# A change to a kernel

A Trainium2 kernel in Tile. Each change is traced through the code before it is run; then its result is given, and at the end why.

## The inputs

From the reference program:

~~~python
D_MODEL = 1024
BATCH = 1
SEQ = 512
DEPTH = 4
N_MIXERS = 3
RMS_EPS = 1e-6
LN_EPS = 1e-5
CONV_WIDTH = 3
SGU_CHUNK = 128
SGU_HALF = 2 * D_MODEL
SGU_GROUPS = 8
SGU_GROUP_DIM = SGU_HALF // SGU_GROUPS
RET_HEADS = 4
RET_QK_DIM = D_MODEL // RET_HEADS
RET_V_DIM = 2 * D_MODEL // RET_HEADS
RET_CHUNK = 128
ROPE_BASE = 10000.0
D_FF = -(-8 * D_MODEL // (3 * 256)) * 256
N_CONV = (DEPTH + 2) // 3
N_SGU = (DEPTH + 1) // 3
N_RET = DEPTH // 3
kernel_name = "hybrid_conv_sgu_retention_trunk"
_drawn_inputs = setup_inputs
def setup_inputs(seed: int = 0) -> dict:
    key = jax.random.key(seed)
    ks = jax.random.split(key, 20)
    f32 = jnp.float32
    nrm = lambda k, shape, scale: jax.random.normal(k, shape, f32) * scale
    D = D_MODEL
    return {
        "x": nrm(ks[0], (BATCH, SEQ, D), 1.0),
        "norm_mix_g": 1.0 + nrm(ks[1], (DEPTH, D), 0.01),
        "norm_ffn_g": 1.0 + nrm(ks[2], (DEPTH, D), 0.01),
        "final_norm_g": 1.0 + nrm(ks[3], (D,), 0.01),
        "conv_w_in": nrm(ks[4], (N_CONV, D, 3 * D), D ** -0.5),
        "conv_w": nrm(ks[5], (N_CONV, CONV_WIDTH, D), CONV_WIDTH ** -0.5),
        "conv_w_out": nrm(ks[6], (N_CONV, D, D), D ** -0.5),
        "sgu_w_in": nrm(ks[7], (N_SGU, D, 2 * SGU_HALF), D ** -0.5),
        "sgu_ln_g": 1.0 + nrm(ks[8], (N_SGU, SGU_HALF), 0.01),
        "sgu_ln_b": nrm(ks[9], (N_SGU, SGU_HALF), 0.01),
        "sgu_w_s": nrm(ks[10], (N_SGU, SGU_GROUPS, SGU_CHUNK, SGU_CHUNK), SGU_CHUNK ** -0.5),
        "sgu_b_s": 1.0 + nrm(ks[11], (N_SGU, SGU_GROUPS, SGU_CHUNK), 0.1),
        "sgu_w_out": nrm(ks[12], (N_SGU, SGU_HALF, D), SGU_HALF ** -0.5),
        "ret_w_in": nrm(ks[13], (N_RET, D, 6 * D), D ** -0.5),
        "ret_w_out": nrm(ks[14], (N_RET, 2 * D, D), (2 * D) ** -0.5),
        "ffn_w_gate": nrm(ks[15], (DEPTH, D, D_FF), D ** -0.5),
        "ffn_w_up": nrm(ks[16], (DEPTH, D, D_FF), D ** -0.5),
        "ffn_w_down": nrm(ks[17], (DEPTH, D_FF, D), D_FF ** -0.5),
    }
def setup_inputs(seed=0):
    import zlib
    import numpy as np
    out = dict(_drawn_inputs(seed))
    spreads = {}
    factors = {'norm_ffn_g': 4.336,
     'final_norm_g': 36.062,
     'sgu_ln_g': 64.0,
     'sgu_ln_b': 64.0,
     'sgu_b_s': 7.499}
    for name, (base, spread) in spreads.items():
        noise = np.random.default_rng([zlib.crc32(name.encode()), seed]).standard_normal(out[name].shape)
        drawn = base * np.exp(spread * noise) if base else spread * noise
        out[name] = __import__('jax').numpy.asarray(drawn.astype(out[name].dtype))
    for name, factor in factors.items():
        out[name] = (out[name] * factor).astype(out[name].dtype)
    return out
~~~

## The kernel

This version passes the check below.

~~~python
import math
from contextlib import ExitStack, contextmanager
from functools import partial
import numpy as np
import concourse.bacc as bacc
import concourse.bass as bass
import concourse.tile as tile
from concourse import mybir
from concourse.bass_utils import run_bass_kernel_spmd
F32 = mybir.dt.float32
F32R = mybir.dt.float32r
AF = mybir.ActivationFunctionType
ALU = mybir.AluOpType
PSUM = bass.MemoryType.PSUM
P = 128
D = 1024
T = 512
DEPTH = 4
NB = D // P
NT = T // P
FF = 2816
NF = FF // P
H = T // 2
FF_PARTS = ((0, 2), (2, 5), (5, 8), (8, 11))
SGU = 2048
GROUPS = 8
HEADS = 4
QK = 256
VD = 512
RMS_EPS = 1e-6
LN_EPS = 1e-5
AHEAD = 2
class Kernel:
    def __init__(self, ctx, tc, a):
        self.tc, self.nc, self.a = tc, tc.nc, a
        pool = lambda name, bufs, **kw: ctx.enter_context(tc.tile_pool(name=name, bufs=bufs, **kw))
        self.const = pool("const", 1)
        self.xp = pool("xp", 1)
        self.opp = pool("opp", 16)
        self.raw = pool("raw", 4)
        self.wp = pool("wp", 4)
        self.tmp = pool("tmp", 3)
        self.mcp = pool("mcp", 4)
        self.small = pool("small", 1)
        self.mm = pool("mm", 6, space=PSUM)
        self.aux = pool("aux", 2, space=PSUM)
        self.chunks, self.ready, self.next = [], {}, 0
        self.late = None
    @contextmanager
    def dense(self):
        with (
            self.tc.tile_pool(name="w7", bufs=4, reuse_waits="tile") as self.w7,
            self.tc.tile_pool(name="sums", bufs=2, reuse_waits="tile") as self.sums,
            self.tc.tile_pool(name="hid", bufs=6, reuse_waits="tile") as self.hid,
            self.tc.tile_pool(name="rp", bufs=1, reuse_waits="tile") as self.rp,
        ):
            yield
    @contextmanager
    def mixed(self):
        with self.tc.tile_pool(name="blk", bufs=30, reuse_waits="tile") as self.blk:
            yield
    def block(self, name, dt=F32):
        return self.blk.tile([P, T], dt, tag="blk", name=name)
    def pair(self, name, dt=F32R):
        return self.opp.tile([P, 2 * T], dt, tag="op", name=name)
    def temp(self, name, width=2 * T):
        return self.tmp.tile([P, width], F32, tag="tmp", name=name)
    def acc(self, name):
        return self.mm.tile([P, T], F32, tag="mm", name=name)
    def plan(self, src, nk, width):
        self.chunks.append((src, nk, width))
    def plan7(self, src):
        self.chunks.append((src, 0, 0))
    def prepare(self, i):
        nc = self.nc
        src, nk, width = self.chunks[i]
        if nk == 0:
            return self.prepare7(i)
        n = nk * width
        raw = self.raw.tile([P, n], F32, tag="raw", name=f"raw{i}")
        nc.sync.dma_start(raw, src)
        h = self.wp.tile([P, n], F32R, tag="h", name=f"wh{i}")
        nc.scalar.copy(h, raw)
        l = self.wp.tile([P, n], F32R, tag="l", name=f"wl{i}")
        nc.vector.tensor_sub(l, raw, h.bitcast(F32))
        return (h.rearrange("p (k m) -> p k m", k=nk), l.rearrange("p (k m) -> p k m", k=nk))
    def prepare7(self, i):
        nc = self.nc
        src = self.chunks[i][0]
        out = [[] for _ in range(8)]
        for half in range(2):
            raw = self.raw.tile([P, NB // 4, 4, P], F32, tag="raw", name=f"raw{i}{half}")
            nc.sync.dma_start(raw, src[half])
            sums = self.sums.tile([P, NB // 4, 4, P], F32, tag="sums", name=f"sums{i}{half}")
            a11, a12, a22, a21 = (raw[:, :, j] for j in range(4))
            s1, s2, s3, s4 = (sums[:, :, j] for j in range(4))
            nc.gpsimd.tensor_add(s1, a21, a22)
            nc.gpsimd.tensor_sub(s2, s1, a11)
            nc.gpsimd.tensor_sub(s4, a12, s2)
            nc.vector.tensor_sub(s3, a11, a21)
            for x, n, first, pool in ((raw, 3, 0, self.w7), (sums, 4, 3, self.wp)):
                h, l = (pool.tile([P, NB // 4, n, P], F32R, tag=part, name=f"w{part}{i}{half}{n}") for part in "hl")
                self.split(x[:, :, :n], h, l)
                for j in range(n):
                    out[first + j] += [(h[:, k, j], l[:, k, j]) for k in range(NB // 4)]
        return out
    def weights(self):
        i = self.next
        for j in range(i, min(i + AHEAD, len(self.chunks))):
            if j not in self.ready and (self.chunks[j][1] or self.chunks[i][1] == 0 or j == i):
                self.ready[j] = self.prepare(j)
        self.next += 1
        return self.ready.pop(i)
    def split(self, src, h, l):
        self.nc.scalar.copy(h, src)
        self.nc.vector.tensor_sub(l, src, h.bitcast(F32))
    def split_block(self, src, name):
        h, l = self.block(name + "h", F32R), self.block(name + "l", F32R)
        self.split(src, h, l)
        return h, l
    def product(self, ps, terms, first=True, last=True, more=False):
        nc = self.nc
        seq = []
        for lh, ll, rh, rl in terms[:-1]:
            seq += [(lh, rh), (lh, rl)]
        seq += [(ll, rh) for lh, ll, rh, rl in terms[:-1]]
        lh, ll, rh, rl = terms[-1]
        seq += [(lh, rh), (lh, rl), (ll, rh)]
        for i, (x, y) in enumerate(seq):
            nc.tensor.matmul(
                ps, x, y, start=first and i == 0, stop=last and i == len(seq) - 1, skip_group_check=more
            )
    def columns(self, name, acts):
        ps = self.acc(name)
        nk = 0
        while nk < len(acts):
            h, l = self.weights()
            n = h.shape[1]
            self.product(
                ps,
                [(h[:, k], l[:, k], acts[nk + k][0], acts[nk + k][1]) for k in range(n)],
                nk == 0,
                nk + n == len(acts),
            )
            nk += n
        return ps
    def columns7(self, name, then):
        nc = self.nc
        w = self.weights()
        c1, c5, c2 = (self.acc(name + n)[:, :H] for n in "152")
        m1, u2, u3, m5 = (self.mcp.tile([P, H], F32, tag="mc", name=name + "m") for i in range(4))
        xs, xt = self.xs, self.xt
        def part(ps, slot, op, at, first):
            at = slice(at * H, (at + 1) * H)
            self.product(
                ps,
                [(*w[slot][k], o[0][:, at], o[1][:, at]) for k, o in enumerate(op)],
                first,
                more=not first,
            )
        y = self.temp(name + "y")
        part(c1, 0, xs, 1, True)
        nc.scalar.copy(m1, c1)
        part(c5, 3, xt, 0, True)
        nc.scalar.copy(m5, c5)
        self.finish()
        part(c1, 4, xt, 1, False)
        nc.scalar.copy(u2, c1)
        part(c2, 1, xs, 3, True)
        nc.vector.tensor_add(y[:, H : 2 * H], c2, m1)
        part(c5, 6, xs, 2, False)
        nc.vector.tensor_add(y[:, :H], c5, u2)
        part(c1, 5, xt, 2, False)
        nc.scalar.copy(u3, c1)
        nc.vector.tensor_add(y[:, 2 * H : 3 * H], m5, u3)
        def end():
            part(c1, 2, xt, 3, False)
            then(y, c1)
        self.late = end
    def finish(self):
        end, self.late = self.late, None
        if end:
            end()
    def rows(self, name, acts):
        out = [self.acc(f"{name}{c}") for c in range(NT)]
        nk = 0
        while nk < len(acts):
            h, l = self.weights()
            n = h.shape[1]
            for c in range(NT):
                t = slice(c * P, (c + 1) * P)
                self.product(
                    out[c],
                    [(acts[nk + k][0][:, t], acts[nk + k][1][:, t], h[:, k], l[:, k]) for k in range(n)],
                    nk == 0,
                    nk + n == len(acts),
                )
            nk += n
        return out
    def squares(self, src):
        nc = self.nc
        sq = self.temp("sq")
        nc.scalar.activation(sq, src, AF.Square)
        if self.sum is None:
            self.sum = self.small.tile([P, T], F32, tag="sum", name="sum", bufs=1)
            nc.gpsimd.tensor_scalar_add(sq[:, T:], sq[:, T:], RMS_EPS * D / P)
            nc.gpsimd.tensor_add(self.sum, sq[:, :T], sq[:, T:])
        else:
            nc.gpsimd.tensor_add(self.sum, self.sum, sq[:, :T])
            nc.gpsimd.tensor_add(self.sum, self.sum, sq[:, T:])
    def rsqrt(self, ps, out, t):
        nc = self.nc
        nc.scalar.sqrt(out, ps)
        nc.vector.reciprocal(out, out)
        nc.vector.tensor_mul(t, out, out)
        nc.vector.scalar_tensor_tensor(t, t, -0.5, ps, ALU.mult, ALU.mult)
        nc.vector.scalar_tensor_tensor(out, t, 1.5, out, ALU.add, ALU.mult)
    def scale_of(self, total, mean, r, t, parts=1):
        ps = self.aux.tile([P, T], F32, tag="aux", name="scale")
        self.nc.tensor.matmul(ps, mean, total, start=True, stop=True)
        for i in range(parts):
            s = slice(i * T // parts, (i + 1) * T // parts)
            self.rsqrt(ps[:, s], r[:, s], t[:, s])
        return r
    def scale_twice(self):
        r = self.rp.tile([P, 2 * T], F32, tag="r", name="r")
        self.scale_of(self.sum, self.mean_d, r[:, :T], r[:, T:])
        self.nc.scalar.copy(r[:, T:], r[:, :T])
        return r
    def scale_of_tokens(self, total, name):
        nc = self.nc
        ps = self.aux.tile([P, NT], F32, tag="aux", name=name + "ps")
        for c in range(NT):
            nc.tensor.matmul(ps[:, c : c + 1], total[:, c * P : (c + 1) * P], self.mean_d[:, :1], start=True, stop=True)
        r = self.small.tile([P, NT], F32, tag="rtok", name=name)
        t = self.small.tile([P, NT], F32, tag="rt", name=name + "t")
        self.rsqrt(ps, r, t)
        return r
    def operand(self, k, g, seven):
        nc = self.nc
        x = self.x[k]
        h, l = self.pair(f"xh{k}"), self.pair(f"xl{k}")
        gm = lambda b: self.gain[:, g * NB + 2 * k + b : g * NB + 2 * k + b + 1]
        self.xs[k] = (h, l)
        if not seven:
            for b in range(2):
                s = slice(b * T, (b + 1) * T)
                nc.scalar.mul(h[:, s], x[:, s], gm(b))
                nc.vector.scalar_tensor_tensor(l[:, s], x[:, s], gm(b), h[:, s].bitcast(F32), ALU.mult, ALU.subtract)
            return
        xg, xt = self.temp("xg"), self.temp("xt")
        for b in range(2):
            nc.scalar.mul(xg[:, b * T : (b + 1) * T], x[:, b * T : (b + 1) * T], gm(b))
        q = lambda t, i: t[:, i * H : (i + 1) * H]
        b12, b11, b22, b21 = (q(xg, i) for i in range(4))
        t1, t2, t3, t4 = (q(xt, i) for i in range(4))
        nc.vector.tensor_sub(t1, b12, b11)
        nc.gpsimd.tensor_sub(t2, b22, t1)
        nc.vector.tensor_sub(t3, b22, b12)
        nc.gpsimd.tensor_sub(t4, b21, t2)
        self.split(xg, h, l)
        th, tl = self.pair(f"th{k}"), self.pair(f"tl{k}")
        self.split(xt, th, tl)
        self.xt[k] = (th, tl)
    def blocks(self):
        return [(h[:, s], l[:, s]) for h, l in self.xs for s in (slice(0, T), slice(T, 2 * T))]
    def leave(self, acts, g, seven=False, final=True):
        nc = self.nc
        if final:
            self.xs, self.xt, self.sum = [None] * (NB // 2), [None] * (NB // 2), None
        self.finish()
        for m in range(NB):
            ps = self.columns("out", acts)
            x = self.x[m // 2]
            s = slice(m % 2 * T, (m % 2 + 1) * T)
            nc.vector.tensor_add(x[:, s], ps, x[:, s])
            if final and m % 2:
                if g is not None:
                    self.operand(m // 2, g, seven)
                self.squares(x)
    def times(self, out, y, c, f):
        nc = self.nc
        n = 3 * H
        nc.vector.tensor_mul(out[:, :n], y[:, :n], f[:, :n])
        nc.vector.tensor_mul(out[:, n:], c, f[:, n:])
    def ffn(self, i, g, seven):
        nc = self.nc
        self.r = None
        for lo, hi in FF_PARTS:
            hid = []
            gate = []
            def gated(y, c):
                if self.r is None:
                    self.r = self.scale_twice()
                self.times(y, y, c, self.r)
                nc.scalar.activation(y, y, AF.Silu)
                nc.vector.tensor_mul(y, y, self.r)
                gate.append(y)
            def upped(y, c):
                self.times(y, y, c, gate.pop())
                h = self.hid.tile([P, 2 * T], F32R, tag="hid", name="hidh")
                l = self.hid.tile([P, 2 * T], F32R, tag="hid", name="hidl")
                self.split(y, h, l)
                hid.extend([(h[:, :T], l[:, :T]), (h[:, T:], l[:, T:])])
            for m in range(lo, hi):
                self.columns7("pg", gated)
                self.columns7("pu", upped)
            self.leave(hid, g, seven, hi == NF // 2)
    def conv(self, j, g, seven):
        nc = self.nc
        self.r = None
        cw = self.conv_w
        for half in range(2):
            acts, got = [], []
            def kept(y, c):
                got.append((y, c))
                if len(got) == 1 and self.r:
                    scaled()
            def scaled():
                (y, c) = got[0]
                self.times(y, y, c, self.r)
                nc.gpsimd.tensor_mul(y, y, self.r)
            def mixed(m, yb, cb):
                if self.r is None:
                    self.r = self.scale_twice()
                    scaled()
                r = self.r
                (yc, _), (yz, cz) = got
                got.clear()
                tap = lambda b, k: cw[:, (j * NB + 2 * m + b) * 3 + k : (j * NB + 2 * m + b) * 3 + k + 1]
                self.times(yc, yz, cz, yc)
                o = yz
                for b in range(2):
                    s = b * T
                    nc.scalar.mul(o[:, s : s + T], yc[:, s : s + T], tap(b, 2))
                    for k in (1, 0):
                        d = 2 - k
                        nc.vector.scalar_tensor_tensor(
                            o[:, s + d : s + T], yc[:, s : s + T - d], tap(b, k), o[:, s + d : s + T], ALU.mult, ALU.add
                        )
                nc.gpsimd.tensor_mul(o, o, r)
                self.times(yb, yb, cb, o)
                h = self.hid.tile([P, 2 * T], F32R, tag="hid", name="yh")
                l = self.hid.tile([P, 2 * T], F32R, tag="hid", name="yl")
                self.split(yb, h, l)
                acts.extend([(h[:, :T], l[:, :T]), (h[:, T:], l[:, T:])])
            for m in range(half * NB // 4, (half + 1) * NB // 4):
                self.columns7("pc", kept)
                self.columns7("pz", kept)
                self.columns7("pb", partial(mixed, m))
            self.leave(acts, g, seven, half == 1)
    def sgu(self, j, g, seven):
        nc, a = self.nc, self.a
        cg = SGU // T
        acts = self.blocks()
        v, rt = [], None
        stats = self.small.tile([P, NT, cg, 6], F32, tag="stats", name="stats")
        for q in range(cg):
            ps = self.rows("pv", acts)
            if rt is None:
                rt = self.scale_of_tokens(self.sum, "rt")
                r = self.scale_of(self.sum, self.mean_d, self.block("r"), self.temp("rs", T))
            v.append([])
            for c in range(NT):
                if c % 2 == 0:
                    two = self.pair("v", F32)
                t = two[:, c % 2 * T : (c % 2 + 1) * T]
                nc.scalar.activation(t, ps[c], AF.Gelu, scale=rt[:, c : c + 1])
                nc.vector.bn_stats(stats[:, c, q], t)
                v[q].append(t)
        mv = self.small.tile([P, NT, 2], F32, tag="mv", name="mv")
        for c in range(NT):
            nc.vector.bn_aggr(mv[:, c], stats[:, c])
        rstd = self.small.tile([P, NT], F32, tag="rstd", name="rstd")
        t = self.small.tile([P, NT], F32, tag="rt", name="rstdt")
        nc.vector.tensor_scalar(mv[:, :, 1], mv[:, :, 1], LN_EPS, None, ALU.add)
        self.rsqrt(mv[:, :, 1], rstd, t)
        for q in range(cg):
            gb = self.temp("gb")
            lg, lb = gb[:, :T], gb[:, T:]
            s = slice(q * T, (q + 1) * T)
            nc.sync.dma_start(lg, a["sgu_ln_g"][j, s].partition_broadcast(P))
            nc.sync.dma_start(lb, a["sgu_ln_b"][j, s].partition_broadcast(P))
            for c in range(NT):
                t = v[q][c]
                nc.vector.tensor_scalar(t, t, mv[:, c, 0:1], rstd[:, c : c + 1], ALU.subtract, ALU.mult)
                nc.gpsimd.tensor_mul(t, t, lg)
                nc.gpsimd.tensor_add(t, t, lb)
        ws, bs = [], []
        for k in range(2):
            w = self.block("ws")
            w4 = w.rearrange("p (g t) -> p g t", t=P)
            nc.sync.dma_start(w4, a["sgu_w_s"][j, :, 4 * k : 4 * k + 4, :])
            nc.gpsimd.affine_select(
                w4, w4, pattern=[[0, 4], [1, P]], compare_op=ALU.is_ge, fill=0.0, base=0, channel_multiplier=-1
            )
            ws.append(w)
            b = self.block("bs")
            nc.sync.dma_start(b, a["sgu_b_s"][j].rearrange("g t -> (g t)")[k * T : (k + 1) * T].partition_broadcast(P))
            bs.append(b)
        for half in range(2):
            us = []
            for m in range(half * NB, half * NB + NB):
                ps = self.columns("pu", acts)
                u = self.temp("u", T)
                nc.vector.tensor_mul(u, ps, r)
                nc.scalar.activation(u, u, AF.Gelu)
                grp = m * P // (SGU // GROUPS)
                at = slice((grp % 4) * P, (grp % 4 + 1) * P)
                col = slice((m % 4) * P, (m % 4 + 1) * P)
                ps = self.acc("ps")
                for c in range(NT):
                    nc.tensor.matmul(
                        ps[:, c * P : (c + 1) * P], v[m // 4][c][:, col], ws[grp // 4][:, at], start=True, stop=True
                    )
                s = self.temp("s", T)
                nc.vector.tensor_add(
                    s.rearrange("p (c t) -> p c t", c=NT),
                    ps.rearrange("p (c t) -> p c t", c=NT),
                    bs[grp // 4][:, at].unsqueeze(1).broadcast_to([P, NT, P]),
                )
                nc.vector.tensor_mul(s, s, u)
                us.append(self.split_block(s, "us"))
            self.leave(us, g, seven, half == 1)
    def retention(self, j, g, seven):
        nc, a = self.nc, self.a
        acts = self.blocks()
        cs = self.pair("cs", F32)
        cos, sin = cs[:, :T], cs[:, T:]
        rr = self.pair("rr", F32)
        nc.sync.dma_start(cos, a["cos"])
        nc.sync.dma_start(sin, a["sin"])
        mean_v = self.block("mean_v")[:, :P]
        nc.gpsimd.memset(mean_v, 1.0 / VD)
        r = rt = None
        y = None
        for hd in range(HEADS):
            rot = []
            for which in ("q", "k"):
                p1 = self.columns(which + "1", acts)
                if r is None:
                    r = self.scale_of(self.sum, self.mean_d, rr[:, :T], rr[:, T:])
                    rt = self.scale_of_tokens(self.sum, "rt")
                    nc.vector.tensor_mul(cos, cos, r)
                    nc.vector.tensor_mul(sin, sin, r)
                p2 = self.columns(which + "2", acts)
                t13, t24 = self.pair("t13", F32), self.temp("t24")
                t1, t3, t2, t4 = t13[:, :T], t13[:, T:], t24[:, :T], t24[:, T:]
                nc.vector.tensor_mul(t1, p1, cos)
                nc.vector.tensor_mul(t2, p2, sin)
                nc.vector.tensor_sub(t1, t1, t2)
                nc.vector.tensor_mul(t3, p2, cos)
                nc.vector.tensor_mul(t4, p1, sin)
                nc.vector.tensor_add(t3, t3, t4)
                h, l = self.pair(which + "h"), self.pair(which + "l")
                self.split(t13, h, l)
                rot.append([(t13[:, s], h[:, s], l[:, s]) for s in (slice(0, T), slice(T, 2 * T))])
            q, k = rot
            pv = self.rows("pv", acts)
            v = []
            for c in range(NT):
                t = self.block("v") if c == NT - 1 else self.temp("v", T)
                nc.scalar.mul(t, pv[c], rt[:, c : c + 1])
                v.append(t if c == NT - 1 else self.split_block(t, "v"))
            dec = self.block("dec")
            nc.sync.dma_start(dec, a["decay"][hd])
            sc = []
            for c in range(NT):
                n = T - c * P
                ps = self.acc("ps")
                key, qry = slice(c * P, (c + 1) * P), slice(c * P, T)
                if c < NT - 1:
                    self.product(
                        ps[:, :n],
                        [(k[b][1][:, key], k[b][2][:, key], q[b][1][:, qry], q[b][2][:, qry]) for b in range(2)],
                    )
                    t = self.temp("s", T)
                else:
                    for b in range(2):
                        nc.tensor.matmul(ps[:, :n], k[b][0][:, key], q[b][0][:, qry], start=b == 0, stop=b == 1)
                    t = self.block("s")
                nc.vector.tensor_mul(t[:, :n], ps[:, :n], dec[:, :n])
                if c < NT - 1:
                    h, l = self.block("sh", F32R), self.block("sl", F32R)
                    nc.scalar.copy(h[:, :n], t[:, :n])
                    nc.vector.tensor_sub(l[:, :n], t[:, :n], h[:, :n].bitcast(F32))
                    sc.append((h, l))
                else:
                    sc.append(t)
            gate = []
            for e in range(VD // P):
                gate.append(self.gate(acts, r))
                if e < VD // P - 2:
                    continue
                for f in range(3) if e == VD // P - 2 else [3]:
                    ps = self.acc("po")
                    col = slice(f * P, (f + 1) * P)
                    for c in range(NT - 1):
                        n = T - c * P
                        self.product(
                            ps[:, c * P :],
                            [(v[c][0][:, col], v[c][1][:, col], sc[c][0][:, :n], sc[c][1][:, :n])],
                            c == 0,
                            False,
                        )
                    nc.tensor.matmul(ps[:, T - P :], v[-1][:, col], sc[-1][:, :P], start=False, stop=True)
                    if f == 0:
                        osum = self.block("osum")
                        nc.scalar.activation(osum, ps, AF.Square)
                        nc.gpsimd.tensor_scalar_add(osum, osum, RMS_EPS * VD / P)
                    else:
                        sq = self.temp("osq", T)
                        nc.scalar.activation(sq, ps, AF.Square)
                        nc.gpsimd.tensor_add(osum, osum, sq)
                    nc.vector.tensor_mul(gate[f], ps, gate[f])
            if y:
                self.leave(y, g, seven, False)
            y = []
            ro = self.scale_of(osum, mean_v, rr[:, T:], self.temp("rs", T))
            for e in range(VD // P):
                nc.vector.tensor_mul(gate[e], gate[e], ro)
                y.append(self.split_block(gate[e], "y"))
        self.leave(y, g, seven)
    def gate(self, acts, r):
        ps = self.columns("pg", acts)
        t = self.block("gate")
        self.nc.vector.tensor_mul(t, ps, r)
        self.nc.scalar.activation(t, t, AF.Silu)
        return t
    def run(self):
        nc, a = self.nc, self.a
        for i in range(DEPTH):
            j, kind = divmod(i, 3)
            if kind == 0:
                for half in range(2):
                    for m in range(half * NB // 4, (half + 1) * NB // 4):
                        for part in (1, 2, 0):
                            self.plan7(a["conv_w_in"][j, part * NB // 2 + m])
                    for m in range(NB):
                        self.plan(a["conv_w_out"][j, m, half], NB // 2, P)
            elif kind == 1:
                for q in range(4):
                    for c in range(4):
                        self.plan(a["sgu_w_v"][j, q, c], 2, T)
                for half in range(2):
                    for m in range(half * NB, half * NB + NB):
                        self.plan(a["sgu_w_u"][j, m], NB, P)
                    for m in range(NB):
                        self.plan(a["sgu_w_out"][j, m, half], NB, P)
            else:
                for hd in range(HEADS):
                    for base in (0, NB):
                        for b in range(2):
                            self.plan(a["ret_w_qk"][j, base + 2 * hd + b], NB, P)
                    for c in range(4):
                        self.plan(a["ret_w_v"][j, hd, c], 2, T)
                    for e in range(4):
                        self.plan(a["ret_w_g"][j, 4 * hd + e], NB, P)
                    if hd:
                        for m in range(NB):
                            self.plan(a["ret_w_out"][j, m, hd - 1], VD // P, P)
                for m in range(NB):
                    self.plan(a["ret_w_out"][j, m, HEADS - 1], VD // P, P)
            for lo, hi in FF_PARTS:
                for m in range(lo, hi):
                    self.plan7(a["ffn_w_gate"][i, m])
                    self.plan7(a["ffn_w_up"][i, m])
                for m in range(NB):
                    self.plan(a["ffn_w_down"][i, m][:, 2 * lo * P : 2 * hi * P], 2 * (hi - lo), P)
        half = NB // 2
        self.x = [self.xp.tile([P, 2 * T], F32, name=f"x{k}") for k in range(half)]
        self.xs, self.xt, self.sum = [None] * half, [None] * half, None
        self.gain = self.const.tile([P, (2 * DEPTH + 1) * NB], F32, name="gain")
        self.conv_w = self.const.tile([P, 2 * NB * 3], F32, name="conv_w")
        for k in range(half):
            nc.scalar.dma_start(
                self.x[k].rearrange("p (b t) -> p b t", b=2),
                a["x"][2 * k * P : 2 * (k + 1) * P, :].rearrange("(b p) t -> p b t", b=2),
            )
            if k == 0:
                nc.scalar.dma_start(self.gain, a["gain"])
        nc.scalar.dma_start(self.conv_w, a["conv_w"])
        self.mean_d = self.const.tile([P, P], F32, name="mean_d")
        nc.gpsimd.memset(self.mean_d, 1.0 / D)
        for k in range(half):
            self.operand(k, 0, True)
        for k in range(half):
            self.squares(self.x[k])
        with self.dense():
            self.conv(0, 1, True)
            self.ffn(0, 2, False)
        with self.mixed():
            self.sgu(0, 3, True)
        with self.dense():
            self.ffn(1, 4, False)
        with self.mixed():
            self.retention(0, 5, True)
        with self.dense():
            self.ffn(2, 6, True)
            self.conv(1, 7, True)
            self.ffn(3, None, False)
        two = self.temp("r")
        r = self.scale_of(self.sum, self.mean_d, two[:, :T], two[:, T:], 2)
        for m in range(NB):
            gm = self.gain[:, 2 * DEPTH * NB + m : 2 * DEPTH * NB + m + 1]
            o = self.temp("fin", T)
            x = self.x[m // 2][:, m % 2 * T : (m % 2 + 1) * T]
            nc.vector.scalar_tensor_tensor(o, x, gm, r, ALU.mult, ALU.mult)
            nc.sync.dma_start(a["out"][m * P : (m + 1) * P, :], o)
def columns_by_two(w):
    n, k, m = w.shape
    w = w.reshape(n, 2, k // (4 * P), 2, P, m // (2 * P), 2, P).transpose(0, 5, 1, 4, 2, 6, 3, 7)
    return np.ascontiguousarray(w.reshape(n, m // (2 * P), 2, P, k // (4 * P), 4, P)[..., [0, 1, 3, 2], :])
def columns_first(w, parts=1):
    n, k, m = w.shape
    w = w.reshape(n, parts, k // P // parts, P, m // P, P).transpose(0, 4, 1, 3, 2, 5)
    w = w.reshape(n, m // P, parts, P, k // parts)
    return np.ascontiguousarray(w[:, :, 0] if parts == 1 else w)
def rows_first(w):
    n, k, m = w.shape
    w = w.reshape(n, k // (2 * P), 2, P, m // T, T).transpose(0, 4, 1, 3, 2, 5)
    return np.ascontiguousarray(w.reshape(n, m // T, k // (2 * P), P, 2 * T))
def tables():
    f = np.float32
    half = QK // 2
    inv = (f(10000.0) ** (-(np.arange(half, dtype=f) / f(half)))).astype(f)
    ang = np.arange(T, dtype=f)[None, :] * inv[:, None]
    lg = np.log(1.0 - 2.0 ** (-5.0 - np.arange(HEADS, dtype=np.float64)))
    diff = np.arange(T)[None, :] - np.arange(P)[:, None]
    dec = np.where(diff[None] >= 0, np.exp(np.maximum(diff, 0)[None] * lg[:, None, None]), 0.0) * QK**-0.5
    return np.cos(ang).astype(f), np.sin(ang).astype(f), dec.astype(f)
def by_partition(v):
    v = np.asarray(v)
    return np.ascontiguousarray(v.reshape(-1, P).T)
def kernel(**inputs):
    i = {k: np.asarray(v) for k, v in inputs.items()}
    cos, sin, dec = tables()
    gain = np.concatenate(
        [np.stack([i["norm_mix_g"], i["norm_ffn_g"]], 1).reshape(2 * DEPTH, D), i["final_norm_g"][None]]
    )
    cw = i["conv_w"].transpose(0, 2, 1).reshape(2, NB, P, 3).transpose(2, 0, 1, 3).reshape(P, -1)
    ret = i["ret_w_in"]
    arrays = {
        "x": np.ascontiguousarray(i["x"][0].T),
        "gain": by_partition(gain),
        "conv_w": np.ascontiguousarray(cw),
        "conv_w_in": columns_by_two(i["conv_w_in"]),
        "conv_w_out": columns_first(i["conv_w_out"], 2),
        "sgu_w_u": columns_first(i["sgu_w_in"][:, :, :SGU]),
        "sgu_w_v": rows_first(i["sgu_w_in"][:, :, SGU:]),
        "sgu_ln_g": i["sgu_ln_g"],
        "sgu_ln_b": i["sgu_ln_b"],
        "sgu_w_s": np.ascontiguousarray(i["sgu_w_s"].transpose(0, 3, 1, 2)),
        "sgu_b_s": i["sgu_b_s"],
        "sgu_w_out": columns_first(i["sgu_w_out"], 2),
        "ret_w_qk": columns_first(ret[:, :, : 2 * D]),
        "ret_w_v": rows_first(ret[:, :, 2 * D : 4 * D]),
        "ret_w_g": columns_first(ret[:, :, 4 * D :]),
        "ret_w_out": columns_first(i["ret_w_out"], 4),
        "ffn_w_gate": columns_by_two(i["ffn_w_gate"]),
        "ffn_w_up": columns_by_two(i["ffn_w_up"]),
        "ffn_w_down": columns_first(i["ffn_w_down"]),
        "cos": cos,
        "sin": sin,
        "decay": dec,
    }
    nc = bacc.Bacc("TRN2", target_bir_lowering=False, num_devices=1)
    aps, feed = {}, {}
    for name, v in arrays.items():
        feed[f"in_{name}"] = v
        aps[name] = nc.dram_tensor(f"in_{name}", v.shape, mybir.dt.from_np(v.dtype), kind="ExternalInput").ap()
    aps["out"] = nc.dram_tensor("out", (D, T), F32, kind="ExternalOutput").ap()
    with tile.TileContext(nc) as tc, ExitStack() as ctx:
        Kernel(ctx, tc, aps).run()
    res = run_bass_kernel_spmd(nc, [feed], core_ids=[0])
    return np.ascontiguousarray(np.asarray(res.results[0]["out"]).T)[None]
~~~

## The check

Each version is built for the chip and then run in the instruction-level simulator with its race detector on. The run must end, and the outputs must be finite and agree with the reference within bounds. A version can fail by a data race, a semaphore race, a deadlock, NaN or inf, wrong values, a read of memory that it has not written, or a refusal by the build. The simulator fills memory that was never written with NaN and refuses most reads of bytes that still belong to an earlier tile. Tile gives a tile its slot at its first write; tiles of one tag take their slots in the order in which the code first writes them, while other ready work may be reordered; a deadlock over slots is found when the kernel is built. The race detector takes semaphore waits and drains, with what follows from them, as order. Queue order serves between TensorE's matmuls and transposes, except in the row-tile case below; on another engine it does not order a compute instruction's write after an earlier compute instruction's read, whatever the distance. It also counts as data races, when nothing orders them, two engines on one PSUM bank and 32-partition quadrant, reads included; two matmuls from different row tiles of one tiling mode into one bank and quadrant; and two Pool instructions in which different Q7 cores both read or both write the same 16 partitions, the cores being counted from each operand's start partition. A wait on an engine's compute instruction covers its earlier compute instructions. Most reads of SBUF or PSUM bytes last written under another tensor's name are refused, padding included.

## Change 1, to the kernel above

~~~diff
--- before.py
+++ after.py
@@ -43,7 +43,8 @@
         self.mcp = pool("mcp", 4)
         self.small = pool("small", 1)
         self.mm = pool("mm", 6, space=PSUM)
-        self.aux = pool("aux", 2, space=PSUM)
+        self.aux = pool("aux", 1, space=PSUM)
+        self.rps = pool("rps", 1, space=PSUM)
         self.chunks, self.ready, self.next = [], {}, 0
         self.late = None
     @contextmanager
@@ -52,12 +53,11 @@
             self.tc.tile_pool(name="w7", bufs=4, reuse_waits="tile") as self.w7,
             self.tc.tile_pool(name="sums", bufs=2, reuse_waits="tile") as self.sums,
             self.tc.tile_pool(name="hid", bufs=6, reuse_waits="tile") as self.hid,
-            self.tc.tile_pool(name="rp", bufs=1, reuse_waits="tile") as self.rp,
         ):
             yield
     @contextmanager
     def mixed(self):
-        with self.tc.tile_pool(name="blk", bufs=30, reuse_waits="tile") as self.blk:
+        with self.tc.tile_pool(name="blk", bufs=29, reuse_waits="tile") as self.blk:
             yield
     def block(self, name, dt=F32):
         return self.blk.tile([P, T], dt, tag="blk", name=name)
@@ -148,7 +148,7 @@
         nc = self.nc
         w = self.weights()
         c1, c5, c2 = (self.acc(name + n)[:, :H] for n in "152")
-        m1, u2, u3, m5 = (self.mcp.tile([P, H], F32, tag="mc", name=name + "m") for i in range(4))
+        m1, u2, m5 = (self.mcp.tile([P, H], F32, tag="mc", name=name + "m") for i in range(3))
         xs, xt = self.xs, self.xt
         def part(ps, slot, op, at, first):
             at = slice(at * H, (at + 1) * H)
@@ -171,8 +171,7 @@
         part(c5, 6, xs, 2, False)
         nc.vector.tensor_add(y[:, :H], c5, u2)
         part(c1, 5, xt, 2, False)
-        nc.scalar.copy(u3, c1)
-        nc.vector.tensor_add(y[:, 2 * H : 3 * H], m5, u3)
+        nc.vector.tensor_add(y[:, 2 * H : 3 * H], c1, m5)
         def end():
             part(c1, 2, xt, 3, False)
             then(y, c1)
@@ -222,11 +221,14 @@
             s = slice(i * T // parts, (i + 1) * T // parts)
             self.rsqrt(ps[:, s], r[:, s], t[:, s])
         return r
-    def scale_twice(self):
-        r = self.rp.tile([P, 2 * T], F32, tag="r", name="r")
-        self.scale_of(self.sum, self.mean_d, r[:, :T], r[:, T:])
-        self.nc.scalar.copy(r[:, T:], r[:, :T])
-        return r
+    def scale_in_psum(self):
+        t = self.temp("rs")
+        r = self.scale_of(self.sum, self.mean_d, t[:, :T], t[:, T:])
+        ps = self.rps.tile([P, T], F32, tag="r", name="rps")
+        self.nc.scalar.copy(ps, r)
+        r2 = self.small.tile([P, H], F32, tag="r2", name="r2")
+        self.nc.vector.tensor_copy(r2, r[:, H:])
+        return ps, r2
     def scale_of_tokens(self, total, name):
         nc = self.nc
         ps = self.aux.tile([P, NT], F32, tag="aux", name=name + "ps")
@@ -283,6 +285,15 @@
         n = 3 * H
         nc.vector.tensor_mul(out[:, :n], y[:, :n], f[:, :n])
         nc.vector.tensor_mul(out[:, n:], c, f[:, n:])
+    def normed(self, y, c):
+        nc = self.nc
+        r, r2 = self.r
+        nc.vector.tensor_mul(y[:, :T], y[:, :T], r)
+        nc.vector.tensor_mul(y[:, T : T + H], y[:, T : T + H], r[:, :H])
+        nc.vector.tensor_mul(y[:, T + H :], c, r2)
+    def normed_again(self, y):
+        y = y.rearrange("p (b t) -> p b t", b=2)
+        self.nc.vector.tensor_mul(y, y, self.r[0].unsqueeze(1).broadcast_to([P, 2, T]))
     def ffn(self, i, g, seven):
         nc = self.nc
         self.r = None
@@ -291,10 +302,10 @@
             gate = []
             def gated(y, c):
                 if self.r is None:
-                    self.r = self.scale_twice()
-                self.times(y, y, c, self.r)
+                    self.r = self.scale_in_psum()
+                self.normed(y, c)
                 nc.scalar.activation(y, y, AF.Silu)
-                nc.vector.tensor_mul(y, y, self.r)
+                self.normed_again(y)
                 gate.append(y)
             def upped(y, c):
                 self.times(y, y, c, gate.pop())
@@ -318,13 +329,12 @@
                     scaled()
             def scaled():
                 (y, c) = got[0]
-                self.times(y, y, c, self.r)
-                nc.gpsimd.tensor_mul(y, y, self.r)
+                self.normed(y, c)
+                self.normed_again(y)
             def mixed(m, yb, cb):
                 if self.r is None:
-                    self.r = self.scale_twice()
+                    self.r = self.scale_in_psum()
                     scaled()
-                r = self.r
                 (yc, _), (yz, cz) = got
                 got.clear()
                 tap = lambda b, k: cw[:, (j * NB + 2 * m + b) * 3 + k : (j * NB + 2 * m + b) * 3 + k + 1]
@@ -338,7 +348,7 @@
                         nc.vector.scalar_tensor_tensor(
                             o[:, s + d : s + T], yc[:, s : s + T - d], tap(b, k), o[:, s + d : s + T], ALU.mult, ALU.add
                         )
-                nc.gpsimd.tensor_mul(o, o, r)
+                self.normed_again(o)
                 self.times(yb, yb, cb, o)
                 h = self.hid.tile([P, 2 * T], F32R, tag="hid", name="yh")
                 l = self.hid.tile([P, 2 * T], F32R, tag="hid", name="yl")
~~~

### Trace

1. The diff, hunk by hunk.
 - `aux` goes from 2 PSUM buffers to 1, and a new PSUM pool `rps` has 1.
 - `rp` is dropped from `dense()`. `blk` goes from 30 to 29 slots.
 - `columns7`: `u3` goes away, and `y[:, 2H:3H]` becomes `c1 + m5` read straight from PSUM. Tag `mc` gets three tiles per call, with 4 slots.
 - `scale_twice` becomes `scale_in_psum`: a `temp("rs")` (tag `tmp`), an `rps` tile [P, 512], and a `small` tile `r2` [P, 256].
 - `normed` and `normed_again` are new Vector multiplies with `r` in PSUM.
 - `ffn` and `conv` use them. Two GpSimd multiplies in `conv` become Vector ones.

2. PSUM space. `mm` 6 + `aux` 1 + `rps` 1 = 8 banks of 2 KiB, and [P, 512] F32 is exactly one bank. The sum equals the eight banks there are, so it fits.

3. `aux` with one slot. In `sgu`, `scale_of_tokens` writes its tile and `rsqrt` reads it to the end; then `scale_of` writes the next. In `retention` the order is `scale_of`, tokens, later `ro`. No reader of an earlier aux tile depends on a later one, since `rt` and `r` land in SBUF. Closed by `self.rsqrt(ps, r, t)` being the last reader each time.

4. SBUF space. In `dense`, `rp` gave back 2 * 512 * 4 = 4096 bytes and `r2` costs 256 * 4 = 1024. In `mixed`, one `blk` slot gives back 2048 against the same 1024. Both totals shrink.

5. `blk` at 29. Is 29 enough in `retention`? At the late gates of a head after the first: `mean_v` 1, previous `y` 4 * 2 = 8, `v` 3 * 2 + 1 = 7, scores 3 * 2 + 1 = 7, gates 4, `osum` 1, in all 28. `dec` is last read by the score multiply, before the first gate is written, so it need not count; even with it the sum is 29. The new `y` splits come after `leave(y, ...)` has read the old eight. In `sgu`: `r` 1, `ws` 2, `bs` 2, `us` 16 = 21. Both fit.

6. `columns7` without `u3`. `nc.vector.tensor_add(y[:, 2 * H : 3 * H], c1, m5)` has one PSUM input and one SBUF input, which is within the Vector engine's limit of one tensor input from PSUM, as the Trainium skill's PSUM page states. `m5` is written by `nc.scalar.copy(m5, c5)` before `finish()`. Then `end()` adds `part(c1, 2, xt, 3, False)` into the same bank; that write follows the read in the code on a tile Tile tracks, so it waits. The value is the same sum as before. Closed.

7. Legality of `normed`. `y[:, :T]` with `r` (PSUM), `y[:, T:T+H]` with `r[:, :H]` (PSUM), and `c` (PSUM) with `r2` (SBUF): never two PSUM tensors. `r2` holds `r[:, H:]`, which is the factor for the second block's second half, columns 3H to 4H. `normed_again` broadcasts one [P, 512] PSUM row over two blocks with a stride of 0, shape [P, 2, 512] on both sides. The factors match the old [r, r] layout. The ScalarE write to PSUM is 4-byte. Values are right if they are reached.

8. `rps` lifetime. One tile per `conv` or `ffn`; the next is first written from the following layer's first `gated` or `mixed`. The last use in the previous layer is run by `self.finish()` in `leave`, before `self.r = None` of the next layer. No cycle here. `self.r` is now a tuple, and `if len(got) == 1 and self.r` remains true once it is set.

9. Tag `tmp` has `self.tmp = pool("tmp", 3)`, and `scale_in_psum` now takes one: `t = self.temp("rs")`. What else of that tag is live at the call? In `ffn`, the first `gated` runs in the `finish()` of the first `pu` call, before that call writes its `y`. Live: the gate's `y`, then `rs`. Two of three. `rs` is freed after `copy(ps, r)` and `tensor_copy(r2, ...)`, then the up `y` is written. That path works.

10. `conv`, first trip, half 0, m = 0, with `self.r = None`. Tile `y` gets its slot at its first write, `nc.vector.tensor_add(y[:, H : 2 * H], c2, m1)`, after `finish()`.
 - `columns7("pc", kept)`: yc takes slot 1; `late` = its end.
 - `columns7("pz", kept)`: `finish()` calls `kept(yc)`; `self.r` is None, so nothing is scaled and `got` holds yc. Then yz takes slot 2.
 - `columns7("pb", ...)`: `finish()` calls `kept(yz)`, so `got` has two. Then yb takes slot 3.
 - `columns7("pc", kept)` for m = 1: its `finish()` calls `mixed(0, yb, cb)`, which finds `self.r is None` and calls `scale_in_psum()`.
 The earlier `xg`, `xt` and `sq` tiles have only reads that come before this, so their slots are recyclable.

11. Can `rs` get a slot there? Its first write is `nc.scalar.sqrt(out, ps)` into `t[:, :T]`. All three slots are held by yc, yz and yb. Pending accesses are:
 - yc: `scaled()` with `normed(y, c)`, then `self.times(yc, yz, cz, yc)` and the taps.
 - yz: `self.times(yc, yz, cz, yc)`, then output `o = yz`.
 - yb: `self.times(yb, yb, cb, o)` and the split.
 Freeing yc needs `normed`, which reads the PSUM tile written by `self.nc.scalar.copy(ps, r)`, and that reads `rs`. Freeing yz needs `times` with the scaled yc, which again stands on `rs`. Freeing yb needs `o`, which needs both. So `rs` waits for a slot whose release depends on `rs`.

12. Could reordering break this ring? Each link is a data dependence or a slot, not queue order. First writes within the tag come in code order, so `rs` cannot precede yb; were that order free, the code gives no line that asks for it. The removed `rp` pool was what gave `r` and its scratch (`r[:, T:]`) their own memory, so the version before needed only the three `y` tiles here.

13. Later trips: `conv` half 1 has `self.r` set, so `kept` scales at once and takes no fourth tile. `conv(1, ...)` starts again with None and would meet the same ring. The final `two = self.temp("r")` is alone.

14. Weighing. The PSUM reads, the bank budget, `blk` at 29 and the direct `c1` read close. The slot ring in the first `mixed` of `conv(0, 1, True)` does not depend on timing: four live tiles of tag `tmp` against three slots, found while the kernel is built, before any value can be compared. The forecast is a deadlock over slots.

Verdict before the run: it deadlocks (chance of passing: 3 in 100).

### Result

The version deadlocked.

~~~text
DeadlockException: Deadlock detected!
Tile rs_666 (needed by I-669, InstActivation from kernel.py::212) is waiting for a slot of tag 'tmp' of pool 'tmp' (bufs=3); all of that tag's slots are held by pby_500, pcy_258, pzy_373.
Tile wh503_756 (needed by I-758, InstTensorCopy from kernel.py::115) is waiting for a slot of tag 'h' of pool 'w7' (bufs=4); all of that tag's slots are held by wh303_471, wh313_486, wh403_598, wh413_613.
Tile raw8_1031 (needed by I-1032, InstDMACopy from kernel.py::81) is waiting for a slot of tag 'raw' of pool 'raw' (bufs=4); all of that tag's slots are held by raw50_749, raw51_764, raw6_880, raw7_1011.
Tile pz1_779 (needed by I-786, InstMatmult from kernel.py::130) is waiting for a slot of tag 'mm' of pool 'mm' (bufs=6); all of that tag's slots are held by pb1_494, pc1_252, pc1_621, pc2_623, pc5_622, pz1_367.
Tile wh6_882 (needed by I-883, InstTensorCopy from kernel.py::83) is waiting for a slot of tag 'h' of pool 'wp' (bufs=4); all of that tag's slots are held by wh404_602, wh414_617, wh504_760, wh514_775.
If the tiles on a line above must be live at the same time, raise bufs= for their tag or give some of them another tag.
  line 683, in kernel: with tile.TileContext(nc) as tc, ExitStack() as ctx:
~~~

## Trying a fix

Step 11 found this ring: `rs_666` waits for one of the 3 slots of `tmp`, held by `pcy_258`, `pzy_373` and `pby_500`. The scratch must live in another tag; `hid` has the width and is still unwritten in that first `mixed`, so SBUF need not grow.

~~~diff
--- before.py
+++ after.py
@@ -223,5 +223,5 @@
         return r
     def scale_in_psum(self):
-        t = self.temp("rs")
+        t = self.hid.tile([P, 2 * T], F32, tag="hid", name="rs")
         r = self.scale_of(self.sum, self.mean_d, t[:, :T], t[:, T:])
         ps = self.rps.tile([P, T], F32, tag="r", name="rps")
~~~

`tmp` again holds only the three `y` tiles. In `hid`, the scratch precedes a layer's own operands, and the previous layer's at most six tiles are last read by matmuls issued earlier, so no ring forms. `conv` then needs four slots a half, and `ffn` up to six only after `rs` is done. No space is added. Left over are a hidden fault in the PSUM reads or in the dtype shared within `hid`; both look sound. Chance of passing: 90 in 100.

The patched version passed the check.

The run confirms that `rs` in `hid` closes the ring and that the rest of the change passes with it; the patched version was not run on a chip. The patch cures the fault for the check. It gives up separate slots: `rs` may wait for a `hid` tile of the previous layer. A pool of its own in `dense()` would avoid that, but for its 4096 bytes per partition other pools would have to shrink, untried. The scratch did not have to leave the tag, as the try says it must: the message also offers more slots for `tmp`, but a fourth would cost 4096 bytes per partition, for which other pools would have to shrink, untried too. No hunk was tested alone.

## Why change 1 failed

The deciding rule is slots per tag against tiles live together: a tile cannot get a slot while each holder's last use depends on that tile. It comes from `self.tmp = pool("tmp", 3)`, the deferred `mixed` and the message. Before the change, the pool `rp` held `r` and its scratch, outside the three slots.

On a chip. The build stops while the instructions are being ordered, so no program exists and nothing reaches a chip.

The trace in hindsight. The forecast was right. Steps 10 and 11 decided it, and step 12 names the removed `rp` pool that had protected the older code.

Step 8 holds for `conv`, but not for `ffn`, where it says that the last use is run in `leave`. There the last use of `r` is in `gated`, which the `finish()` of the last `pu` call runs. That is still before the next layer, so its conclusion stands.

Step 13 is false where it says that the final `two = self.temp("r")` "is alone". The loop after it makes eight `self.temp("fin", T)` tiles of the same tag while `r` is still read. With `two` holding one slot, they rotate over the other two, so nothing blocks.

The counts of 8 PSUM banks, 28 or 29 `blk` tiles, 21 in `sgu`, and 4096, 2048 and 1024 bytes recount correctly. The patched version keeps the one `aux` slot, the direct `c1` read, the `rps` bank and `blk` at 29, which settles those doubts for the check.

To carry over. When a change moves a scratch tile from its own pool into a shared rotating tag, count the tiles of that tag live at each call site, deferred callbacks included, and, where no slot is free, ask whether every holder's last use depends on the new tile, directly or through another tile.
